# A change to a kernel

A Trainium2 kernel in Tile. Each change is traced through the code before it is run; then its result is given, and at the end why.

## The inputs

From the reference program:

~~~python
D_MODEL = 2048
BATCH = 1
SEQ = 512
DEPTH = 1
GRID_W = 64
MIX_DIM = D_MODEL
CONV_DIM = MIX_DIM // 2
NA_HEADS = 16
NA_HEAD_DIM = 64
NA_DIM = NA_HEADS * NA_HEAD_DIM
CONV_K = 31
WIN_H = 8
WIN_W = 16
IN_COLS = 2 * CONV_DIM + 3 * NA_DIM
D_FF = 5632
FFN_K = 3
EPS = 1e-6
kernel_name = "hybrid_conformer_conv_natten_convffn"
_drawn_inputs = setup_inputs
def setup_inputs(seed: int = 0) -> dict:
    key = jax.random.key(seed)
    ks = jax.random.split(key, 18)
    L = DEPTH
    def nrm(k, shape, scale):
        return jax.random.normal(k, shape, jnp.float32) * scale
    return {
        "x": nrm(ks[0], (BATCH, SEQ, D_MODEL), 1.0),
        "attn_norm_g": 1.0 + nrm(ks[1], (L, D_MODEL), 0.02),
        "w_in": nrm(ks[2], (L, D_MODEL, IN_COLS), D_MODEL ** -0.5),
        "conv_dw_w": nrm(ks[3], (L, CONV_K, CONV_DIM), CONV_K ** -0.5),
        "conv_dw_b": nrm(ks[4], (L, CONV_DIM), 0.02),
        "conv_ln_g": 1.0 + nrm(ks[5], (L, CONV_DIM), 0.02),
        "conv_ln_b": nrm(ks[6], (L, CONV_DIM), 0.02),
        "rpb": nrm(ks[7], (L, NA_HEADS, 2 * WIN_H - 1, 2 * WIN_W - 1), 0.1),
        "conv_out_g": 1.0 + nrm(ks[8], (L, CONV_DIM), 0.02),
        "na_out_g": 1.0 + nrm(ks[9], (L, NA_DIM), 0.02),
        "w_out": nrm(ks[10], (L, MIX_DIM, D_MODEL), MIX_DIM ** -0.5),
        "ffn_norm_g": 1.0 + nrm(ks[11], (L, D_MODEL), 0.02),
        "w_up": nrm(ks[12], (L, D_MODEL, 2 * D_FF), D_MODEL ** -0.5),
        "ffn_dw_w": nrm(ks[13], (L, FFN_K, 2 * D_FF), FFN_K ** -0.5),
        "ffn_dw_b": nrm(ks[14], (L, 2 * D_FF), 0.02),
        "w_down": nrm(ks[15], (L, D_FF, D_MODEL), D_FF ** -0.5),
        "final_norm_g": 1.0 + nrm(ks[16], (D_MODEL,), 0.02),
    }
def setup_inputs(seed=0):
    import zlib
    import numpy as np
    out = dict(_drawn_inputs(seed))
    spreads = {}
    factors = {'conv_dw_b': 2.711,
     'conv_ln_g': 4.234,
     'conv_ln_b': 4.912,
     'conv_out_g': 5.575,
     'na_out_g': 5.259,
     'ffn_norm_g': 5.03,
     'ffn_dw_b': 5.051,
     'final_norm_g': 2.902}
    for name, (base, spread) in spreads.items():
        noise = np.random.default_rng([zlib.crc32(name.encode()), seed]).standard_normal(out[name].shape)
        drawn = base * np.exp(spread * noise) if base else spread * noise
        out[name] = __import__('jax').numpy.asarray(drawn.astype(out[name].dtype))
    for name, factor in factors.items():
        out[name] = (out[name] * factor).astype(out[name].dtype)
    return out
~~~

## The kernel

This version passes the check below. Parts that the changes do not touch are left out, as marked.

~~~python
from contextlib import ExitStack, contextmanager, nullcontext
import numpy as np
import concourse.bass as bass
import concourse.tile as tile
from concourse import mybir
from concourse.masks import make_identity
from concourse._compat import with_exitstack
F32 = mybir.dt.float32
F32R = mybir.dt.float32r
AF = mybir.ActivationFunctionType
ALU = mybir.AluOpType
AX = mybir.AxisListType
P = 128
D = 2048
S = 512
GW = 64
CONV = 1024
HEADS = 16
DH = 64
NA = 1024
CK = 31
WH = 8
WW = 16
FF = 5632
EPS = 1e-6
KD = D // P
NC_ = CONV // P
NP_ = HEADS // 2
NF = FF // P
U = 8
PAD = CK // 2
HG = 8
NB = GW // HG
QUADS = ((1, 2), (3, 4)), ((5, 6), (7, 0))
SLOTS = 3 * DH
TURNS = (((0, 1, 5, 1, 0), (1, 1, 5, 1, 0)), ((0, 0, 0, 1, 1), (1, 0, 0, 2, 1)), ((2, 0, 1, 3, 1), (3, 0, 2, 3, 2)),
         ((4, 0, 4, 2, 3), (5, 1, 0, 2, 5)), ((4, 1, 0, 1, 5), (5, 0, 5, 1, 4)), ((6, 1, 1, 3, 5), (7, 1, 2, 2, 6)))
H = S // 2
NK = NF // 2
KEEP = 4
NT = 75
NR = 9
AHEAD = 3
FAR = 8
NW = 4
WARM = 8
ROWS = 4
SOONER = 100
TAPS = 4
NEG = -1.0e30
TURN = (3, 2, 4, 5, 1, 0, 6)
FIRST = (3, 2, 5, 0)
TURN2 = (3, 0, 4, 1, 2, 6, 5)
Q = D // 2 // S
TAIL = 4
ROW = 2048
ORDER = "aaaaVVqaqaqaqaqqqq"
NORM_AT = 5
LATER = (5, 6)
RA_AFTER = 5
PCOLS = [("g1", KD), ("dww", NC_ * CK), ("dwb", NC_), ("lng", NC_), ("lnb", NC_), ("cog", NC_),
         ("nag", NC_), ("g2", KD), ("fww", 2 * NF * 3), ("fwb", 2 * NF)]
POFF = {}
_o = 0
for _n, _w in PCOLS:
    POFF[_n] = _o
    _o += _w
NPAR = _o
@with_exitstack
def layer(ctx: ExitStack, tc: tile.TileContext, xT, xg, xn, xw, w_0, w_in, w_v, w_out, w_up, w_down, par, tab, g3, out):
    nc = tc.nc
    consts = ctx.enter_context(tc.tile_pool(name="consts", bufs=1))
    wpool = ctx.enter_context(tc.tile_pool(name="w", bufs=3))
    tp = ctx.enter_context(tc.tile_pool(name="t", bufs=NT))
    sm = ctx.enter_context(tc.tile_pool(name="sm", bufs=2))
    dram = ctx.enter_context(tc.tile_pool(name="dram", bufs=1, space=bass.MemoryType.DRAM))
    psm = ctx.enter_context(tc.tile_pool(name="psm", bufs=3, space=bass.MemoryType.PSUM))
    psa = ctx.enter_context(tc.tile_pool(name="psa", bufs=1, space=bass.MemoryType.PSUM))
    @contextmanager
    def shifted(by):
        at = tc.cur_priority
        tc.cur_priority = max(at + by, 0)
        yield
        tc.cur_priority = at + (tc.cur_priority - max(at + by, 0))
    def t2(name, dt=F32):
        return tp.tile([P, S], dt, tag="t2k", name=name)
    def t4(shape, name):
        return wpool.tile(shape, F32, tag="raw", name=name, bufs=NR)
    prm = consts.tile([P, NPAR], F32, name="prm")
    g1 = consts.tile([P, KD], F32, name="g1")
    def pc(name, i):
        o = POFF[name] + i
        return prm[:, o:o + 1]
    ones_r = consts.tile([P, P], F32R, name="ones")
# ... lines 95 to 98 left out
    ps = psm.tile([P, S], F32, tag="mm", name="warm")
    for _ in range(WARM):
        nc.tensor.matmul(ps[:, :P], ones, ones, start=True, stop=True)
    ident = consts.tile([P, P], F32, name="ident")
    make_identity(nc, ident)
    def raw_unit(src, n):
        raw = t4([P, U * P], "raw")
        return raw, nc.sync.dma_start(raw[:, :n], src)
    def parts(raw, n):
        hi = wpool.tile([P, U * P], F32R, tag="whi", name="whi", bufs=NW)
        lo = wpool.tile([P, U * P], F32R, tag="wlo", name="wlo", bufs=NW)
        with tc.issue_after(copies.pop().ins) if copies else nullcontext():
            i = nc.scalar.activation(hi[:, :n], raw[:, :n], AF.Copy)
        j = nc.vector.tensor_sub(lo[:, :n], raw[:, :n], hi[:, :n].bitcast(F32))
        with tc.issue_after(j.ins), shifted(600):
            for _ in range(min(len(taps), TAPS)):
                taps.pop(0)()
        return hi, lo, i, j
    def unit(src, n):
        return parts(raw_unit(src, n)[0], n)[:2]
    tight, taps, copies = [], [], []
    def group(ps, ws, ms, first, last):
        for k, ((hi, _, wk), (mh, ml)) in enumerate(zip(ws, ms)):
            hi = hi[:, wk * P:(wk + 1) * P]
            nc.tensor.matmul(ps, hi, mh, start=first and k == 0, stop=False)
            nc.tensor.matmul(ps, hi, ml, start=False, stop=False)
        for k, ((_, lo, wk), (mh, _)) in enumerate(zip(ws, ms)):
            i = nc.tensor.matmul(ps, lo[:, wk * P:(wk + 1) * P], mh, start=False, stop=last and k == len(ws) - 1)
        return i
    steps, asteps = [], []
    def tick(behind):
        for todo in (steps, asteps):
            while todo:
                try:
                    with tc.issue_after(behind.ins):
                        next(todo[0])
                    break
                except StopIteration:
                    todo.pop(0)
    plan, made = [], []
    def weights():
        at = weights.at
        weights.at += 1
        for i in range(at, min(at + 1 + FAR, len(plan))):
            if i in sums:
                sums.pop(i)()
        while len(made) < min(at + 1 + AHEAD, len(plan)):
            made.append(plan[len(made)]())
        return made[at]
    weights.at = 0
    sums = {}
    A11, A12, A21, A22 = range(4)
    wsum = {c: [dram.tile([P, U * P], F32, name=f"ws{c}_{k}") for k in range(NK)] for c in (1, 2, 4, 6)}
    jobs = [(c, k) for c in (1, 4, 2, 6) for k in range(NK)]
    open_job = []
    def behind(i, ins):
        tc.add_manual_dep(i.ins, ins.ins.name,
                          mybir.DependencyInfo(mybir.DependencyClass.Sync, mybir.DependencyReason.DATA),
                          reason="behind")
    def sum_ahead(ins):
        job = jobs.pop(0) if jobs else None
        if job:
            c, k = job
            a = {1: w_down[k, A22], 2: w_down[k, A21], 4: wsum[1][k], 6: wsum[4][k]}[c]
            behind(nc.gpsimd.dma_start(wsum[c][k], a), ins)
        if open_job:
            c, k = open_job.pop()
            nc.gpsimd.dma_start(wsum[c][k], w_down[k, {1: A21, 2: A11, 4: A11, 6: A12}[c]], accum_op=ALU.add,
                                max_dma_last_dim=ROW)
        if job:
            open_job.append(job)
    def split(src, g, name):
        h, l = t2(name + "h", F32R), t2(name + "l", F32R)
        nc.scalar.activation(h, src, AF.Copy, scale=g)
        nc.vector.scalar_tensor_tensor(l, src, g, h.bitcast(F32), op0=ALU.mult, op1=ALU.subtract)
        return h, l
    def sum_sq(acc, src, first, to=slice(0, S)):
        if first:
            nc.scalar.activation(acc, src, AF.Square)
        else:
            q = t2("sq")[:, to]
            nc.scalar.activation(q, src, AF.Square)
            nc.vector.tensor_add(acc, acc, q)
    def stat():
        if where:
            return psa.tile([P, S], F32, tag="tr", name="st", bufs=2)
        return psa.tile([P, 2, S], F32, tag="sc", name="st")[:, 0]
    where = []
    def root_steps(sums, n, name, bank=None, keep=None):
        v, r, y = (sm.tile([P, S // P], F32, tag="rs" + c, name="rs" + c) for c in "vry")
        h = sm.tile([P, S // P], F32R, tag="rsh", name="rsh")
        nc.vector.tensor_scalar(v, sums, 1.0 / n, EPS, op0=ALU.mult, op1=ALU.add)
        nc.scalar.activation(r, v, AF.Sqrt)
        nc.vector.tensor_mul(y, r, r)
        nc.vector.tensor_add(y, y, v)
        nc.vector.reciprocal(y, y)
        nc.vector.scalar_tensor_tensor(y, y, 2.0, r, op0=ALU.mult, op1=ALU.mult)
        nc.vector.tensor_copy(h, y)
        nc.vector.tensor_sub(v, y, h.bitcast(F32))
        if keep is not None:
            nc.vector.tensor_copy(keep, y)
        dg = [t2("dg", F32R) for _ in range(2)]
        for d, x in zip(dg, (h.bitcast(F32), v)):
            for i in range(S // P):
                nc.vector.tensor_scalar(d[:, i * P:(i + 1) * P], ident, x[:, i:i + 1], None, op0=ALU.mult)
        yield
        ps = bank() if bank else stat()
        for i in range(2):
            nc.tensor.matmul(ps, ones_r, dg[i], start=i == 0, stop=i == 1)
        res = t2(name)
        nc.scalar.activation(res, ps, AF.Copy)
        return res
    def rsqrt_steps(acc, n, name, bank=None):
        ps = stat()
        for i in range(S // P):
            nc.tensor.matmul(ps[:, i:i + 1], acc[:, i * P:(i + 1) * P], ones[:, 0:1], start=True, stop=True)
        return (yield from root_steps(ps[:, :S // P], n, name, bank))
    xs, x1 = [], []
    pin = tc.keep_in_program_order
    def split_x(k, x, g=None):
        h, l = t2("xh", F32R), t2("xl", F32R)
        g = (g1 if g is None else g)[:, k:k + 1]
        pin(nc.scalar.activation(h, x, AF.Copy, scale=g))
        pin(nc.vector.scalar_tensor_tensor(l, x, g, h.bitcast(F32), op0=ALU.mult, op1=ALU.subtract))
        xs.append((h, l))
    def piece(k0, k1):
        n = 3 * (k1 - k0) * P
        raw, i = raw_unit(w_0[:, 3 * k0 * P:3 * k1 * P], n)
        pin(i)
        w = parts(raw, n)
        for i in w[2:]:
            pin(i)
        pieces.append((k0, k1, [w[0]], w[1]))
    squares = sm.tile([P, S // P, 2], F32, tag="ss", name="ss")
    def square(t, i):
        x = t4([P, D // 2], "xn")
        pin(nc.sync.dma_start(x, xn[t * P:(t + 1) * P, i * D // 2:(i + 1) * D // 2]))
        pin(nc.scalar.activation(x, x, AF.Square, accum_out=squares[:, t, i:i + 1]))
    pieces, early = [], []
    todo = [(t, i) for t in range(S // P) for i in range(2)]
    for k in range(ROWS):
        n = 3 * P
        both = t4([P, S + n + KD], "xw")
        m = S + n + (0 if k else KD)
        pin(nc.sync.dma_start(both[:, :m], xw[k][:, :m]))
        x, raw, lo = both[:, :S], both[:, S:S + n], t2("wel", F32R)[:, :n]
        if k:
            split_x(k, x)
            his = [t2("weh", F32R)[:, :n]]
            pin(nc.scalar.activation(his[0], raw, AF.Copy))
        else:
            his = [t2("weh", F32R)[:, :P], t2("weh", F32R)[:, P:n]]
            h, l = t2("xh", F32R), t2("xl", F32R)
            g = both[:, S + n:S + n + 1]
            pin(nc.scalar.activation(h[:, :H], x[:, :H], AF.Copy, scale=g))
            pin(nc.vector.tensor_copy(his[0], raw[:, :P]))
            pin(nc.vector.tensor_scalar(h[:, H:], x[:, H:], g, None, op0=ALU.mult))
            pin(nc.scalar.activation(his[1], raw[:, P:], AF.Copy))
            pin(nc.vector.tensor_copy(g1, both[:, S + n:]))
            pin(nc.vector.scalar_tensor_tensor(l, x, g, h.bitcast(F32), op0=ALU.mult, op1=ALU.subtract))
            xs.append((h, l))
        o = 0
        for h in his:
            to = slice(o, o + h.shape[-1])
            pin(nc.vector.tensor_sub(lo[:, to], raw[:, to], h.bitcast(F32)))
            o = to.stop
        pieces.append((k, k + 1, his, lo))
    for p in range(ROWS // 2, KD // 2):
        x = t4([P, 2 * S], "x")
        pin(nc.sync.dma_start(x, xg[p]))
        for k in range(2):
            split_x(2 * p + k, x[:, k * S:(k + 1) * S])
        piece(2 * p, 2 * p + 2)
        if p > 2:
            square(*todo.pop(0))
    for u in range(2):
        raw, i = raw_unit(w_in[1, :, u * U * P:(u + 1) * U * P], U * P)
        pin(i)
        early.append(raw)
        while len(todo) > 2 * (1 - u):
            square(*todo.pop(0))
    last = pin(nc.sync.dma_start(prm, par))
    for i in range(6):
        plan.append(lambda i=i: parts(early[i - 4], U * P)[:2] if i > 3 else None)
    a_, q_, v_ = iter(range(NC_)), iter(range(NP_)), iter(range(2))
    for step in ORDER:
        if step == "V":
            half = next(v_)
            for u in range(KD // 2):
                plan.append(lambda half=half, u=u: unit(w_v[half, u], U * P))
            continue
        i = next(a_ if step == "a" else q_)
        for n in ((NC_ + i, i) if step == "a" else (2 * NC_ + j * NP_ + i for j in range(2))):
            for u in range(KD // U):
                plan.append(lambda n=n, u=u: unit(w_in[n, :, u * U * P:(u + 1) * U * P], U * P))
    del plan[6:14]
    for half in range(2):
        for d in range(KD):
            plan.append(lambda half=half, d=d: unit(w_out[half, d], U * P))
    rstd, late = [], []
    rstd_t = consts.tile([P, S // P], F32, name="rstdt")
    def stats1():
        for _ in range(2):
            yield
        sums = sm.tile([P, S // P], F32, tag="s1", name="s1")
        nc.vector.tensor_reduce(sums, squares, axis=AX.X, op=ALU.add)
        rstd.append((yield from root_steps(sums, D, "rstd1", keep=rstd_t)))
    steps.append(stats1())
    def project(n):
        ps = psm.tile([P, S], F32, tag="mm", name="pj")
        for u in range(KD // U):
            w = weights()
            m = group(ps, [(*w, k) for k in range(U)], xs[u * U:(u + 1) * U], u == 0, u == KD // U - 1)
            behind_unit(m)
        return ps
    def behind_unit(m):
        tick(m)
        if weights.at > 6 and weights.at % 2:
            sum_ahead(m)
        while late:
            late.pop()()
    vs = []
    def project_v(half):
        if half:
            banks = [psm.tile([P, S], F32, tag="mm", name="pv") for _ in range(3)]
            banks.append(psa.tile([P, S], F32, tag="po", name="pv"))
        else:
            two = psa.tile([P, 2, S], F32, tag="sc", name="pv")
            banks = [psa.tile([P, S], F32, tag="tr", name="pv", bufs=2) for _ in range(2)] + [two[:, 0], two[:, 1]]
        for u in range(KD // 2):
            w = weights()
            last = u == KD // 2 - 1
            todo = [(x, l, k, c) for x, l in ((0, 0), (1, 0), (0, 1)) for k in range(2) for c in range(S // P)]
            if last:
                todo.sort(key=lambda a: a[3])
            for x, l, k, c in todo:
                m = nc.tensor.matmul(banks[c], xs[2 * u + k][x][:, c * P:(c + 1) * P], w[l][:, k * S:(k + 1) * S],
                                     start=u == x == l == k == 0, stop=last and l == k == 1)
            behind_unit(m)
        vs.append([])
        for c, ps in enumerate(banks):
            vs[-1].append(t2("v"))
            if c % 2:
                nc.vector.tensor_scalar(vs[-1][c], ps, rstd_t[:, c:c + 1], None, op0=ALU.mult)
            else:
                nc.scalar.activation(vs[-1][c], ps, AF.Copy, scale=rstd_t[:, c:c + 1])
    def grid(t):
        return t.rearrange("p (r g c) -> p g r c", g=NB, r=WH)
    def blocks(t):
        return t.rearrange("p (g r c) -> p g r c", g=NB, r=WH)
    ys, ypair, gate = [], [], []
    def glu(i):
        pg = gate.pop() if gate else project(NC_ + i)
        pv = project(i)
        late.append(lambda: gated(i, pg, pv))
    def first_glu():
        three = [psa.tile([P, S], F32, tag="tr", name="pj", bufs=2) for _ in range(2)]
        three.append(psm.tile([P, S], F32, tag="mm", name="pj"))
        for n, (k0, k1, his, lo) in enumerate(pieces):
            hi = [h[:, o:o + P] for h in his for o in range(0, h.shape[-1], P)]
            if n > 5:
                weights()
            for k in range(k0, k1):
                for x in range(2):
                    for i, ps in enumerate(three):
                        nc.tensor.matmul(ps, hi[3 * (k - k0) + i], xs[k][x], start=k == x == 0, stop=False)
            for k in range(k0, k1):
                for i, ps in enumerate(three):
                    o = (3 * (k - k0) + i) * P
                    m = nc.tensor.matmul(ps, lo[:, o:o + P], xs[k][0], start=False, stop=k == KD - 1)
            if n > 5:
                tick(m)
        gate.append(three[2])
        gated(0, *three[:2])
    def gated(i, pg, pv):
        g = t2("gate")
        nc.vector.tensor_mul(g, pg, rstd[0])
        nc.scalar.activation(g, g, AF.Sigmoid)
        nc.vector.tensor_mul(g, g, rstd[0])
        h = t2("ch")
        nc.vector.tensor_mul(grid(h), blocks(pv), blocks(g))
        if i % 2 == 0:
            ypair.append(t4([P, 2, S], "y"))
        y = ypair[-1][:, i % 2]
        def tap(j):
            o = POFF["dww"] + i * CK + j
            a, b = max(PAD - j, 0), S + min(PAD - j, 0)
            if j == PAD:
                nc.vector.tensor_scalar(y, h, prm[:, o:o + 1], pc("dwb", i), op0=ALU.mult, op1=ALU.add)
            else:
                nc.vector.scalar_tensor_tensor(y[:, a:b], h[:, a + j - PAD:b + j - PAD], prm[:, o:o + 1], y[:, a:b],
                                               op0=ALU.mult, op1=ALU.add)
        taps.extend(lambda j=j: tap(j) for j in [PAD] + [j for j in range(CK) if j != PAD])
        ys.append(y)
    ma, ra = [], []
    def group_a():
        yield
        while taps:
            yield
        acc = t2("acc")
        nc.vector.tensor_add(acc, ys[0], ys[1])
        for i in range(2, NC_):
            nc.vector.tensor_add(acc, acc, ys[i])
        yield
        ps = psa.tile([P, 2, S], F32, tag="sc", name="st")[:, 0]
        nc.tensor.matmul(ps, ones, acc, start=True, stop=True)
        mu = t2("mu")
        nc.vector.tensor_scalar(mu, ps, 1.0 / CONV, None, op0=ALU.mult)
        acc = t2("acc")
        for i in range(NC_):
            nc.vector.tensor_sub(ys[i], ys[i], mu)
            sum_sq(acc, ys[i], i == 0)
        yield
        yield
        r = yield from rsqrt_steps(acc, CONV, "rln")
        acc = t2("acc")
        for i in range(NC_):
            nc.vector.tensor_mul(ys[i], ys[i], r)
            nc.scalar.activation(ys[i], ys[i], AF.Silu, scale=pc("lng", i), bias=pc("lnb", i))
            ma.append(split(ys[i], pc("cog", i), "ma"))
        for i in range(NC_):
            sum_sq(acc, ys[i], i == 0)
        for _ in range(RA_AFTER):
            yield
        ra.append((yield from rsqrt_steps(acc, CONV, "ra",
                                          lambda: psa.tile([P, S], F32, tag="po", name="st"))))
    mb, rb = [], []
    acc_na = t2("accna")
    def qk(p):
        got = []
        for j, nm in enumerate("qk"):
            ps = project(2 * NC_ + j * NP_ + p)
            got.append(t2(nm))
            nc.vector.tensor_mul(got[-1], ps, rstd[0])
        return got
    def attend(p, q, k):
        hps = [slice(j * DH, (j + 1) * DH) for j in range(2)]
        v, soft = vs[2 * p // NP_], []
        cols = [slice(p % (NP_ // 2) * P + j * DH, p % (NP_ // 2) * P + (j + 1) * DH) for j in range(2)]
        def scores(quad, both, more=False):
            todo = [[], []]
            for i, (odd, even) in enumerate(quad):
                if even:
                    todo[i] += [(odd, 0, odd - 1, 3), (even, 3, even - 1, 3)]
                else:
                    todo[i] += [(odd, 0, odd - 1, 2), (odd, 2, 0, 2), (even, 4, even, 2)]
            order = [(1, 0), (1, 1), (0, 0), (0, 1)] if len(todo[1]) > 2 else [(0, 0), (1, 0), (0, 1), (1, 1)]
            order += [(1, 2)] * (len(todo[1]) > 2)
            for i, n in order:
                b, to, g, w = todo[i][n]
                for j, hp in enumerate(hps):
                    m = nc.tensor.matmul(both[j][hps[i], to * DH:(to + w) * DH], q[hp, b * DH:(b + 1) * DH],
                                         k[hp, g * DH:(g + w) * DH], start=True, stop=True)
                    if more or (i, n, j) != (*order[0], 0):
                        pin(m)
        def softmax(both, tb):
            for j in range(2):
                flat = t2("s")[:, :2 * SLOTS]
                s = flat.rearrange("p (i k) -> p i k", i=2)
                nc.vector.scalar_tensor_tensor(flat, both[j], DH ** -0.5, tb[:, j], op0=ALU.mult, op1=ALU.add)
                nm = sm.tile([P, 2], F32, tag="nm", name="nm")
                nc.vector.tensor_reduce(nm, s, axis=AX.X, op=ALU.max, negate=True)
                su = sm.tile([P, 2], F32, tag="su", name="su")
                for i in range(2):
                    nc.scalar.activation(s[:, i], s[:, i], AF.Exp, bias=nm[:, i:i + 1], accum_out=su[:, i:i + 1])
                nc.vector.reciprocal(su, su)
                for i in range(2):
                    nc.scalar.activation(s[:, i], s[:, i], AF.Copy, scale=su[:, i:i + 1])
                soft.append(flat)
        pts = []
        def turn(two, more):
            for j in range(2):
                s, ps = soft.pop(0), two[j].rearrange("p (h c k) -> p c h k", h=2, c=3)
                for c in range(3):
                    m = nc.tensor.transpose(ps[:, c], s[:, c * P:(c + 1) * P], ident)
                    if more or c or j:
                        pin(m)
        def turned_p(two):
            for ps in two:
                pt = t2("pt")[:, :2 * SLOTS]
                with shifted(-SOONER):
                    i = nc.scalar.activation(pt, ps, AF.Copy)
                pts.append(pt)
            copies[:] = [i]
        def values(po):
            for n, slot in enumerate(TURNS):
                for i, (g, quad, at, w, b) in enumerate(slot):
                    for j in (1, 0):
                        m = nc.tensor.matmul(po[i][hps[j], b * DH:(b + w) * DH], v[g // 2][hps[i], cols[j]],
                                             pts[2 * quad + j][hps[i], at * DH:(at + w) * DH],
                                             start=n == 0, stop=n == len(TURNS) - 1, skip_group_check=True)
                        if (n, i, j) != (0, 0, 1):
                            pin(m)
        tabs = [t4([P, 2, 2 * SLOTS], "tab") for _ in QUADS]
        for n, tb in enumerate(tabs):
            i = nc.sync.dma_start(tb, tab[2 * p:2 * p + 2, :, n * 2 * SLOTS:(n + 1) * 2 * SLOTS]
                                  .rearrange("h p k -> p h k"))
            if p == 0:
                pin(i)
        yield
        def banks(name):
            two = psa.tile([P, 2, S], F32, tag="sc", name=name)
            return [two[:, j, :2 * SLOTS] for j in range(2)] + [
                psa.tile([P, 2 * SLOTS], F32, tag="tr", name=name, bufs=2) for _ in range(2)]
        four = banks("sc")
        scores(QUADS[0], four[:2])
        scores(QUADS[1], four[2:], True)
        softmax(four[:2], tabs[0])
        softmax(four[2:], tabs[1])
        for _ in range(4 if p in LATER else 3):
            yield
        four = banks("trp")
        turn(four[:2], False)
        turn(four[2:], True)
        turned_p(four)
        yield
        two = psa.tile([P, 2, S], F32, tag="sc", name="po")
        po = [two[:, i] for i in range(2)]
        values(po)
        ao = t2("ao")
        nc.scalar.activation(grid(ao), blocks(po[0]), AF.Copy)
        nc.vector.tensor_add(grid(ao), grid(ao), blocks(po[1]))
        mb.append(split(ao, pc("nag", p), "mb"))
        sum_sq(acc_na, ao, p == 0)
        yield
    p, n = -1, 0
    for step in ORDER:
        if step == "a":
            if n < 2:
                with tc.issue_after(last.ins):
                    glu(n) if n else first_glu()
            else:
                glu(n)
            n += 1
            continue
        if step == "V":
            project_v(len(vs))
            continue
        p += 1
        steps.append(attend(p, *qk(p)))
        if p == NORM_AT:
            asteps.append(group_a())
    x2 = []
    for d in range(KD):
        xk = t2("x2")
        nc.sync.dma_start(xk, xT[d // 2][:, d % 2 * S:(d % 2 + 1) * S])
        x2.append(xk)
    def out_half(m, read):
        for d in range(KD):
            w = weights()
            ps = psm.tile([P, S], F32, tag="mm", name="po2")
            i = group(ps, [(*w, k) for k in range(U)], m, True, True)
            tick(i)
            if d % 3 == 0:
                sum_ahead(i)
            read(d, ps)
    wait = []
    def norm_b():
        rb.append((yield from rsqrt_steps(acc_na, NA, "rna")))
    def read_a(d, ps):
        wait.append((d, ps))
        while ra and wait:
            d, ps = wait.pop(0)
            t = t2("oa")
            nc.vector.tensor_mul(t, ps, ra[0])
            nc.vector.tensor_add(x2[d], x2[d], t)
    steps.append(norm_b())
    assert len(ma) == NC_
    out_half(ma, read_a)
    assert not steps and not asteps and not wait
    acc2 = t2("acc2")
    xt = dram.tile([S // P, P, D], F32, name="xt")
    comb = [[] for _ in range(7)]
    def halves(src, c):
        t = t2("xc", F32R)
        nc.scalar.activation(t[:, :H], src, AF.Copy)
        nc.vector.tensor_sub(t[:, H:], src, t[:, :H].bitcast(F32))
        comb[c].append(t)
    def turned(d):
        ps = psa.tile([P, S // P, P], F32, tag="tr", name="trx", bufs=2)
        for t in range(S // P):
            nc.tensor.transpose(ps[:, t, :], x2[d][:, t * P:(t + 1) * P], ident)
        r = t2("xt").rearrange("p (t k) -> p t k", t=S // P)
        nc.scalar.activation(r, ps, AF.Copy, scale=1.0 if d < KD // 2 else -1.0)
        nc.scalar.dma_start(xt[:, :, d * P:(d + 1) * P].rearrange("t p k -> p t k"), r)
    def after(d, ps):
# ... lines 585 to 587 left out
        t = t2("b")
        nc.scalar.activation(t, x2[d], AF.Copy, scale=pc("g2", d))
        bs[d % 2] = t[:, :H], t[:, H:]
        if d % 2 == 0:
# ... lines 592 to 606 left out
        for i in (d - 1, d):
            sum_sq(acc2, x2[i], i == 0)
        for i in (d - 2, d - 1):
            if i >= 0:
                turned(i)
    bs = [None, None]
    rstd2 = []
    fwn = consts.tile([P, 3 * NF], F32, name="fwn")
    nc.vector.tensor_scalar(fwn, prm[:, POFF["fww"] + 3 * NF:POFF["fww"] + 6 * NF], -1.0, None, op0=ALU.mult)
    def stats2():
        rstd2.append((yield from rsqrt_steps(acc2, D, "rstd2")))
        turned(KD - 1)
    def factors(f, at):
        def load(q):
            a["q", q] = raw_unit(w_up[f, q], U * P)[0]
            return a["q", q]
        def summed(c, q1, q2):
            a[c] = raw_unit(w_up[f, q1], U * P)[0]
            nc.gpsimd.dma_start(a[c], w_up[f, q2], accum_op=ALU.add)
        def make(c):
            if c in plain and ("q", plain[c]) not in a:
                load(plain[c])
            if c in plain:
                return a["q", plain[c]]
            if c == 1:
                return a[1]
            if c == 4:
                add(a[2], a[2], load(A22))
            elif c == 6:
                add(a[2], a[2], a["q", A12])
            return a[2]
        a = {}
        plain = {0: A22, 3: A11, 5: A12}
        sums[at + TURN.index(2)] = lambda: summed(2, A21, A11)
        sums[at + TURN.index(1)] = lambda: summed(1, A22, A21)
        return [lambda c=c: parts(make(c), U * P)[:2] for c in TURN]
    add = nc.vector.tensor_add
    for f in range(NF):
        plan.extend(factors(f, len(plan)))
    order2 = [*range(NK - KEEP // 2, NK), *range(NK - KEEP // 2)]
    def unit2(c, k):
        return unit(wsum[c][k] if c in wsum else w_down[k, {0: A22, 3: A11, 5: A12}[c]], U * P)
    for c in TURN2:
        for k in order2:
            plan.append(lambda c=c, k=k: (unit2(c, k), pre.pop(0) if pre else operand(c, k)))
    out_half(mb, after)
    where.append(1)
    steps.append(stats2())
    pa = psa.tile([P, 2, S], F32, tag="sc", name="pu")[:, 0]
    pe = psa.tile([P, S], F32, tag="po", name="pu")
    pd_, pb, pc_ = (psm.tile([P, S], F32, tag="mm", name="pu") for _ in range(3))
    for x in (pe, pd_, pb):
        nc.tensor.matmul(x, comb[3][0][:, :P], comb[3][0], start=True, stop=True)
    def up(f, done):
        def product(c, ps, more):
            hi, lo = wt = weights()
            turns = [(part, n, k) for part, n in ((lo, H), (hi, S))[::-1 if c in FIRST else 1]
                     for k in range(U)]
            if f == 0 and c == 3:
                turns.sort(key=lambda a: a[2])
            for j, (part, n, k) in enumerate(turns):
                i = nc.tensor.matmul(ps[:, :n], part[:, k * P:(k + 1) * P], comb[c][k][:, :n],
                                     start=j == 0 and not more, stop=j == 2 * U - 1, skip_group_check=more)
                if j == 0 and tight:
                    pin(i)
            tick(i)
            done(TURN.index(c), i)
        def copied(to, ps):
            with shifted(-100):
                nc.scalar.activation(to, ps, AF.Copy)
        def folded(to, ps):
            nc.scalar.activation(to, ps[..., H:], AF.Copy)
            add(to, to, ps[..., :H])
        product(3, pa, False)
        tight[:] = [1] * (f > 0)
        copied(pd_, pa)
        product(2, pc_, False)
        w = t2("w")[:, :H]
        folded(w, pc_)
        product(4, pa, True)
        copied(pe, pa)
        product(5, pd_, True)
# ... lines 689 to 694 left out
        by = v.rearrange("p (i t) -> p i t", i=2)
# ... lines 696 to 701 left out
    def conv3(a, n):
        y = t2("uy")
        o = POFF["fww"] + 3 * n
        w, o = (prm, o) if n < NF else (fwn, o - POFF["fww"] - 3 * NF)
        nc.scalar.activation(y, a, AF.Identity, scale=w[:, o + 1:o + 2], bias=pc("fwb", n))
        nc.vector.scalar_tensor_tensor(y[:, 1:], a[:, :S - 1], w[:, o:o + 1], y[:, 1:], op0=ALU.mult, op1=ALU.add)
        nc.vector.scalar_tensor_tensor(y[:, :S - 1], a[:, 1:], w[:, o + 2:o + 3], y[:, :S - 1],
                                       op0=ALU.mult, op1=ALU.add)
        return y
    hs = [None] * NF
    hd = [dram.tile([P, S], F32, name=f"h{f}") for f in range(NF - KEEP)]
# ... lines 713 to 753 left out
    pre = []
    def again(at, i):
        if at in (1, 3):
            pre.extend(operand(TURN2[0], k) for k in order2[len(pre):KEEP // 2 + (at > 1)])
        for _ in range(6):
            if back:
                f = back.pop(0)
                hs[f] = t2("h")
                behind(nc.gpsimd.dma_start(hs[f], hd[f]), i)
    def paced(at, i):
        if at == 3:
            sum_ahead(i)
# ... lines 766 to 769 left out
    def four(first):
        if first:
            b = psa.tile([P, 2, S], F32, tag="sc", name="pd2")
            return [b[:, 0], b[:, 1]] + [psa.tile([P, S], F32, tag="tr", name="pd", bufs=2) for _ in range(2)]
        return [psm.tile([P, S], F32, tag="mm", name="pd") for _ in range(3)] + [psa.tile([P, S], F32, tag="po",
                                                                                         name="pd")]
    def product2(c, ps, more):
        def feed(got, banks, start, stop):
            for kind in range(3):
                for i in banks:
                    t, d = divmod(i, Q)
                    d = slice(d * S, (d + 1) * S)
                    for j, ((wh, wl), h) in enumerate(got):
                        o = H if kind == 1 else 0
                        w = wl if kind == 2 else wh
                        m = nc.tensor.matmul(ps[i], h[:, o + t * P:o + (t + 1) * P], w[:, d],
                                             start=start and not more and kind == 0 and j == 0,
                                             stop=stop and kind == 2 and j == len(got) - 1, skip_group_check=more)
            return m
# ... lines 789 to 797 left out
    def rest(th, dh):
        r = []
        for i in range(2 * Q):
            t, d = divmod(i, Q)
            x = t2("xr")
            o = (Q * dh + d) * S
            nc.sync.dma_start(x, xt[2 * th + t][:, o:o + S])
            r.append(x)
        return r
    gs = []
    def factors3():
        for d in range(2 * Q):
            gs.append(t2("g3"))
            nc.sync.dma_start(gs[d], g3[:, d * S:(d + 1) * S])
            yield
        for g in gs[Q:]:
            nc.vector.tensor_scalar(g, g, -1.0, None, op0=ALU.mult)
            yield
    sq = [sm.tile([P, 2, 2 * Q], F32, tag="sq", name="sq") for _ in range(2)]
    def taken(x, ps):
        for a, b in zip(x, ps):
            add(a, a, b)
            yield
    def ready(x, ps, th, dh, only=range(2 * Q), whole=False, fused=()):
        for i in only:
            t, d = divmod(i, Q)
# ... lines 824 to 834 left out
    def prime(x):
        primed.extend(four(True))
        for a, b in zip(x, primed):
            nc.scalar.activation(b, a, AF.Copy)
            yield
    def all_but_one(th, t):
        m = sm.tile([P, 1], F32, tag="nm", name="rsm")
        nc.vector.tensor_reduce(m, sq[th][:, t, :2 * Q - 1], axis=AX.X, op=ALU.add)
        nc.vector.tensor_scalar(m, m, 1.0 / D, EPS, op0=ALU.mult, op1=ALU.add)
        return m
    def write(th, t, ys, most=None, fused=()):
        most = most or all_but_one(th, t)
        v, r, y = (sm.tile([P, 1], F32, tag="rs" + c, name="rs" + c) for c in "vry")
# ... lines 848 to 853 left out
        for d in range(Q):
            for dh in range(2):
# ... lines 856 to 865 left out
                yield
    def run(c, ps, more):
        for _ in product2(c, ps, more):
            pass
    def then(*g):
        for x in g:
            yield from x
# ... lines 873 to 901 left out
def _cols(a):
    return np.asarray(a).reshape(-1, P).T
def _units(w):
    k, n = w.shape
    return w.reshape(k // P, P, n // P, P).transpose(2, 1, 0, 3).reshape(n // P, P, k)
def kernel(**inputs):
# ... lines 908 to 911 left out
    by = np.arange(S).reshape(WH, NB, HG).transpose(1, 0, 2).reshape(-1)
# ... lines 913 to 937 left out
    tab = np.full((HEADS, P, 2, 6, DH), NEG, rpb.dtype)
    for n, quad in enumerate(QUADS):
# ... lines 940 to 948 left out
    tab = tab.reshape(HEADS, P, -1)
# ... lines 950 to 954 left out
    args = [nc.dram_tensor(f"in_{n}", v.shape, mybir.dt.from_np(v.dtype), kind="ExternalInput").ap()
            for n, v in arrays.items()]
    out = nc.dram_tensor("out_T", (S, D), F32, kind="ExternalOutput").ap()
# ... lines 958 to 962 left out
~~~

## The check

Each version is built for the chip and then run in the instruction-level simulator with its race detector on. The run must end, and the outputs must be finite and agree with the reference within bounds. A version can fail by a data race, a semaphore race, a deadlock, NaN or inf, wrong values, a read of memory that it has not written, or a refusal by the build. The simulator fills memory that was never written with NaN and refuses most reads of bytes that still belong to an earlier tile. Tile gives a tile its slot at its first write; tiles of one tag take their slots in the order in which the code first writes them, while other ready work may be reordered; a deadlock over slots is found when the kernel is built.

## Change 1, to the kernel above

~~~diff
--- before.py
+++ after.py
@@ -54,7 +54,7 @@
 Q = D // 2 // S
 TAIL = 4
 ROW = 2048
-ORDER = "aaaaVVqaqaqaqaqqqq"
+ORDER = "aaaaaVVqaaqaqqqqqq"
 NORM_AT = 5
 LATER = (5, 6)
 RA_AFTER = 5
@@ -131,7 +131,9 @@
             while todo:
                 try:
                     with tc.issue_after(behind.ins):
-                        next(todo[0])
+                        alone = next(todo[0])
+                    if alone:
+                        return
                     break
                 except StopIteration:
                     todo.pop(0)
@@ -182,9 +184,9 @@
     def stat():
         if where:
             return psa.tile([P, S], F32, tag="tr", name="st", bufs=2)
-        return psa.tile([P, 2, S], F32, tag="sc", name="st")[:, 0]
+        return psa.tile([P, S], F32, tag="po", name="st")
     where = []
-    def root_steps(sums, n, name, bank=None, keep=None):
+    def root_steps(sums, n, name, keep=None):
         v, r, y = (sm.tile([P, S // P], F32, tag="rs" + c, name="rs" + c) for c in "vry")
         h = sm.tile([P, S // P], F32R, tag="rsh", name="rsh")
         nc.vector.tensor_scalar(v, sums, 1.0 / n, EPS, op0=ALU.mult, op1=ALU.add)
@@ -202,17 +204,17 @@
             for i in range(S // P):
                 nc.vector.tensor_scalar(d[:, i * P:(i + 1) * P], ident, x[:, i:i + 1], None, op0=ALU.mult)
         yield
-        ps = bank() if bank else stat()
+        ps = stat()
         for i in range(2):
             nc.tensor.matmul(ps, ones_r, dg[i], start=i == 0, stop=i == 1)
         res = t2(name)
         nc.scalar.activation(res, ps, AF.Copy)
         return res
-    def rsqrt_steps(acc, n, name, bank=None):
+    def rsqrt_steps(acc, n, name):
         ps = stat()
         for i in range(S // P):
             nc.tensor.matmul(ps[:, i:i + 1], acc[:, i * P:(i + 1) * P], ones[:, 0:1], start=True, stop=True)
-        return (yield from root_steps(ps[:, :S // P], n, name, bank))
+        return (yield from root_steps(ps[:, :S // P], n, name))
     xs, x1 = [], []
     pin = tc.keep_in_program_order
     def split_x(k, x, g=None):
@@ -312,11 +314,11 @@
             behind_unit(m)
         return ps
     def behind_unit(m):
+        while late:
+            late.pop()()
         tick(m)
         if weights.at > 6 and weights.at % 2:
             sum_ahead(m)
-        while late:
-            late.pop()()
     vs = []
     def project_v(half):
         if half:
@@ -348,9 +350,11 @@
         return t.rearrange("p (g r c) -> p g r c", g=NB, r=WH)
     ys, ypair, gate = [], [], []
     def glu(i):
+        g = []
         pg = gate.pop() if gate else project(NC_ + i)
+        late.append(lambda: g.append(gates(pg)))
         pv = project(i)
-        late.append(lambda: gated(i, pg, pv))
+        late.append(lambda: gated(i, g.pop(), pv))
     def first_glu():
         three = [psa.tile([P, S], F32, tag="tr", name="pj", bufs=2) for _ in range(2)]
         three.append(psm.tile([P, S], F32, tag="mm", name="pj"))
@@ -369,12 +373,14 @@
             if n > 5:
                 tick(m)
         gate.append(three[2])
-        gated(0, *three[:2])
-    def gated(i, pg, pv):
+        gated(0, gates(three[0]), three[1])
+    def gates(pg):
         g = t2("gate")
         nc.vector.tensor_mul(g, pg, rstd[0])
         nc.scalar.activation(g, g, AF.Sigmoid)
         nc.vector.tensor_mul(g, g, rstd[0])
+        return g
+    def gated(i, g, pv):
         h = t2("ch")
         nc.vector.tensor_mul(grid(h), blocks(pv), blocks(g))
         if i % 2 == 0:
@@ -400,7 +406,7 @@
         for i in range(2, NC_):
             nc.vector.tensor_add(acc, acc, ys[i])
         yield
-        ps = psa.tile([P, 2, S], F32, tag="sc", name="st")[:, 0]
+        ps = stat()
         nc.tensor.matmul(ps, ones, acc, start=True, stop=True)
         mu = t2("mu")
         nc.vector.tensor_scalar(mu, ps, 1.0 / CONV, None, op0=ALU.mult)
@@ -420,8 +426,7 @@
             sum_sq(acc, ys[i], i == 0)
         for _ in range(RA_AFTER):
             yield
-        ra.append((yield from rsqrt_steps(acc, CONV, "ra",
-                                          lambda: psa.tile([P, S], F32, tag="po", name="st"))))
+        ra.append((yield from rsqrt_steps(acc, CONV, "ra")))
     mb, rb = [], []
     acc_na = t2("accna")
     def qk(p):
@@ -431,11 +436,14 @@
             got.append(t2(nm))
             nc.vector.tensor_mul(got[-1], ps, rstd[0])
         return got
-    def attend(p, q, k):
-        hps = [slice(j * DH, (j + 1) * DH) for j in range(2)]
-        v, soft = vs[2 * p // NP_], []
-        cols = [slice(p % (NP_ // 2) * P + j * DH, p % (NP_ // 2) * P + (j + 1) * DH) for j in range(2)]
-        def scores(quad, both, more=False):
+    hps = [slice(j * DH, (j + 1) * DH) for j in range(2)]
+    qks = []
+    def attention():
+        def banks(name):
+            two = psa.tile([P, 2, S], F32, tag="sc", name=name)
+            return [two[:, j, :2 * SLOTS] for j in range(2)] + [
+                psa.tile([P, 2 * SLOTS], F32, tag="tr", name=name, bufs=2) for _ in range(2)]
+        def scores(q, k, quad, both, more):
             todo = [[], []]
             for i, (odd, even) in enumerate(quad):
                 if even:
@@ -452,6 +460,7 @@
                     if more or (i, n, j) != (*order[0], 0):
                         pin(m)
         def softmax(both, tb):
+            soft = []
             for j in range(2):
                 flat = t2("s")[:, :2 * SLOTS]
                 s = flat.rearrange("p (i k) -> p i k", i=2)
@@ -465,22 +474,26 @@
                 for i in range(2):
                     nc.scalar.activation(s[:, i], s[:, i], AF.Copy, scale=su[:, i:i + 1])
                 soft.append(flat)
-        pts = []
-        def turn(two, more):
-            for j in range(2):
-                s, ps = soft.pop(0), two[j].rearrange("p (h c k) -> p c h k", h=2, c=3)
+            return soft
+        def turn(soft, four):
+            for n, (s, ps) in enumerate(zip(soft, four)):
+                ps = ps.rearrange("p (h c k) -> p c h k", h=2, c=3)
                 for c in range(3):
                     m = nc.tensor.transpose(ps[:, c], s[:, c * P:(c + 1) * P], ident)
-                    if more or c or j:
+                    if n or c:
                         pin(m)
-        def turned_p(two):
-            for ps in two:
+        def turned_p(four):
+            pts = []
+            for ps in four:
                 pt = t2("pt")[:, :2 * SLOTS]
                 with shifted(-SOONER):
                     i = nc.scalar.activation(pt, ps, AF.Copy)
                 pts.append(pt)
             copies[:] = [i]
-        def values(po):
+            return pts
+        def values(p, pts, po):
+            v = vs[2 * p // NP_]
+            cols = [slice(at, at + DH) for at in (p % (NP_ // 2) * P + j * DH for j in range(2))]
             for n, slot in enumerate(TURNS):
                 for i, (g, quad, at, w, b) in enumerate(slot):
                     for j in (1, 0):
@@ -489,38 +502,39 @@
                                              start=n == 0, stop=n == len(TURNS) - 1, skip_group_check=True)
                         if (n, i, j) != (0, 0, 1):
                             pin(m)
-        tabs = [t4([P, 2, 2 * SLOTS], "tab") for _ in QUADS]
-        for n, tb in enumerate(tabs):
-            i = nc.sync.dma_start(tb, tab[2 * p:2 * p + 2, :, n * 2 * SLOTS:(n + 1) * 2 * SLOTS]
-                                  .rearrange("h p k -> p h k"))
-            if p == 0:
-                pin(i)
-        yield
-        def banks(name):
-            two = psa.tile([P, 2, S], F32, tag="sc", name=name)
-            return [two[:, j, :2 * SLOTS] for j in range(2)] + [
-                psa.tile([P, 2 * SLOTS], F32, tag="tr", name=name, bufs=2) for _ in range(2)]
-        four = banks("sc")
-        scores(QUADS[0], four[:2])
-        scores(QUADS[1], four[2:], True)
-        softmax(four[:2], tabs[0])
-        softmax(four[2:], tabs[1])
-        for _ in range(4 if p in LATER else 3):
-            yield
-        four = banks("trp")
-        turn(four[:2], False)
-        turn(four[2:], True)
-        turned_p(four)
-        yield
-        two = psa.tile([P, 2, S], F32, tag="sc", name="po")
-        po = [two[:, i] for i in range(2)]
-        values(po)
-        ao = t2("ao")
-        nc.scalar.activation(grid(ao), blocks(po[0]), AF.Copy)
-        nc.vector.tensor_add(grid(ao), grid(ao), blocks(po[1]))
-        mb.append(split(ao, pc("nag", p), "mb"))
-        sum_sq(acc_na, ao, p == 0)
-        yield
+        def taken(p, po):
+            ao = t2("ao")
+            nc.scalar.activation(grid(ao), blocks(po[0]), AF.Copy)
+            nc.vector.tensor_add(grid(ao), grid(ao), blocks(po[1]))
+            mb.append(split(ao, pc("nag", p), "mb"))
+            sum_sq(acc_na, ao, p == 0)
+        pts = None
+        for p in range(NP_ + 1):
+            while len(qks) < min(p + 1, NP_):
+                yield
+            if p < NP_:
+                tabs = [t4([P, 2, 2 * SLOTS], "tab") for _ in QUADS]
+                for n, tb in enumerate(tabs):
+                    nc.sync.dma_start(tb, tab[2 * p:2 * p + 2, :, n * 2 * SLOTS:(n + 1) * 2 * SLOTS]
+                                      .rearrange("h p k -> p h k"))
+            yield
+            if p:
+                po = [psa.tile([P, S], F32, tag="po", name="po"), psm.tile([P, S], F32, tag="mm", name="po")]
+                values(p - 1, pts, po)
+            if p < NP_:
+                four = banks("sc")
+                for n, quad in enumerate(QUADS):
+                    scores(*qks[p], quad, four[2 * n:][:2], p or n)
+            if p:
+                taken(p - 1, po)
+            if p == NP_:
+                return
+            soft = [s for n in range(2) for s in softmax(four[2 * n:][:2], tabs[n])]
+            for i in range(4 if p in LATER else 3):
+                yield i == 0
+            four = banks("trp")
+            turn(soft, four)
+            pts = turned_p(four)
     p, n = -1, 0
     for step in ORDER:
         if step == "a":
@@ -535,7 +549,9 @@
             project_v(len(vs))
             continue
         p += 1
-        steps.append(attend(p, *qk(p)))
+        qks.append(qk(p))
+        if p == 0:
+            steps.append(attention())
         if p == NORM_AT:
             asteps.append(group_a())
     x2 = []
~~~

### Trace

1. The hunks in order.
   - `ORDER` is rearranged.
   - `tick` gains `alone` and may return before `asteps`.
   - `stat()` moves from tag `sc` to `po` (psa, one slot).
   - `root_steps` and `rsqrt_steps` lose `bank`.
   - `behind_unit` runs `late` before `tick`.
   - `glu`, `first_glu` and `gated` are split by `gates`.
   - `group_a` uses `stat()` for both its mean and `ra`.
   - `attend` becomes one generator, `attention`, fed by `qks`. Its `po` pair is now one `po` bank and one `mm` bank (psm, three slots).
   - The main loop appends to `qks`.

2. `ORDER` = `aaaaaVVqaaqaqqqqqq` holds a = 5+2+1 = 8, q = 1+1+6 = 8 and V = 2. It still starts with `aa`, so `del plan[6:14]` still removes the entries of glu 0 and glu 1. The plan is built from the same string, so weights match their users.

3. `late` and `gates`: for i=1, `late` holds only the gates closure. It runs in `behind_unit` of `project(1)` at u=0, so `g` has one entry before `g.pop()`. `gated(1, ...)` runs in the first `behind_unit` of the next project. For i=4 that is `project_v(0)`. `rstd[0]` exists after the fourth tick of `first_glu`: two yields, then the `root_steps` yield, then the end. Names and reads close.

4. Taps: each `parts` removes up to 4, and each glu adds 31. After `first_glu` there are 31, and after glu 1 there are 23. At the first V unit there are 64+31 = 95, and after both V steps 35. After q0 there are 19, after a5 3, after a6 19, after q1 34 and after a7 18. After q2 there are 33, q3 17 and q4 1; q5 reaches 0. So `while taps` does not delay `group_a`.

5. Tag `raw` (9 slots): four `y` pairs, two `tab` tiles and one unit being split make 7 in program order. It fits.

6. Tick numbering, with tick 1 the first after `steps.append(attention())`: a5 1-4, a6 5-8, q1 9-12, a7 13-16, q2 17-20, q3 21-24, q4 25-28, q5 29-32, q6 33-36, q7 37-40. `out_half(ma, read_a)` with d=0..15 takes ticks 41-56, one per d.

7. The attention phases:
   - p=0 loads tabs at 1 and scores at 2. It turns at 5, then waits.
   - p=1 loads at 13, scores at 14 and turns at 17. `qks` reaches 3 after tick 20.
   - p=2 loads at 21, scores at 22. p=3 is at 25 and 26, p=4 at 29 and 30, p=5 at 33 and 34.
   - p=5 is in `LATER`, so four yields put its turn and the tabs of p=6 at 38. Scores of p=6 are at 39.
   - p=6 turns at 43, where p=7 loads. Scores of p=7, with `values(6, ...)`, are at 44.
   - p=7 turns at 47, and `values(7, ...)` comes at 48.

   `yield i == 0` makes ticks 34, 39 and 44 return without touching `asteps`.

8. `group_a` is appended after q5. Its yields are one at the start, one after the sum, two after the squares, one in `root_steps`, five for `RA_AFTER` and one in the second `root_steps`. It ends on the twelfth `next`. The sixth fills `ma`. The served ticks are 33, 35, 36, 37, 38, 40, 41, 42, 43, 45, 46, 47. `ma` is complete at tick 40, the last tick before `assert len(ma) == NC_`, so the assert holds.

9. Does `ra` come in time for `read_a`? It is appended at tick 47, which is d=6. Until then `wait.append((d, ps))` keeps each `ps` unread, because `while ra and wait` is false. By the end of d=2 the tiles of d=0, 1 and 2 hold all three `mm` slots. The tile of d=3 cannot be first written until `nc.vector.tensor_mul(t, ps, ra[0])` has read d=0.

10. The same count on the old code gives twelve uninterrupted nexts. Eight fall in q6 and q7, so `ra` comes at d=3, already one `mm` tile beyond three. If `issue_after` binds as a hard edge, that also looks blocked, yet that version passes. The count therefore cannot rest on that edge alone. A tolerant reading, in which the `ra` matmuls may be scheduled ahead of the d=3 matmuls, explains the pass: the old `ra` needed no `mm` bank, and its `po` bank was not contended by attention. The new code has to be tested under that tolerant reading too.

11. Without the edge, can the new `ra` work run ahead of d=3? Its banks come from `psa.tile([P, S], F32, tag="po", name="st")`, at ticks 46 and 47. Earlier in the `po` tag comes the tile of tick 44: `po = [psa.tile([P, S], F32, tag="po", name="po"), psm.tile([P, S], F32, tag="mm", name="po")]`. With one `po` slot, written in code order, the `ra` statistic waits until that tile is finished with.

12. Finishing it needs all the `po[0]` writes of `values(6, ...)`. Each slot of `TURNS` writes `po[0]` for i=0 and `po[1]` for i=1. Every matmul except `(n, i, j) == (0, 0, 1)` is pinned to program order, so from slot 1 on the `po[0]` writes stand behind a `po[1]` write of slot 0. `po[1]` is an `mm` tile that comes after d=3 (tick 44) in the tag's order, hence behind d=0, 1 and 2, none of which is released.

13. The cycle: `mm` slots of d=0..2 wait for `ra`; `ra` waits for the `po` slot; the `po` slot waits for the pinned `values(6, ...)`; that waits for an `mm` slot. With the `issue_after` edges it is shorter still, since the tick 47 matmuls come behind d=6. A miscount of one or two nexts would not help: `ra` would move from d=6 to d=5 or d=4, still after d=2.

14. Remaining places. While projects run, `mm` is safe: `late` now runs before `tick`, so at most the current `ps` and `po[1]` live there, two of three. `project_v(1)` takes three `mm` and the `po` bank before attention exists. `sc` and `tr` tiles of scores are read by `softmax` before `banks("trp")` is written. `values` reads `vs[0]` for p up to 3 and `vs[1]` after, both made before q0. The transposes and products go to PSUM and are read by ScalarE and VectorE, with one PSUM tensor input per VectorE instruction, as the Trainium skill's PSUM page requires.

15. Weighing: names, shapes and operands close, and the assert on `ma` holds with no tick to spare. The fault is slot starvation of `mm`: three `alone` returns delay `ra` to d=6, while attention now needs both an `mm` and the `po` bank in between. It does not depend on timing, and the build should meet it before any simulation. The remaining doubt is step 10, where the old count shows the builder to be more tolerant than the strict reading. The forecast is a deadlock over slots.

Verdict before the run: it deadlocks (chance of passing: 8 in 100).

### Result

The version deadlocked.

~~~text
DeadlockException: Deadlock detected!
Tile po2_4335 (needed by I-4336, InstMatmult from kernel.py::123) is waiting for a slot of tag 'mm' of pool 'psm' (bufs=3); all of that tag's slots are held by po2_4213, po2_4246, po2_4277.
Tile whi_4461 (needed by I-4463, InstActivation from kernel.py::111) is waiting for a slot of tag 'whi' (without tag= or offset=, a tile's tag is its name) of pool 'w' (bufs=4); all of that tag's slots are held by whi_4209, whi_4242, whi_4273, whi_4331.
Tile raw_4836 (needed by I-4837, InstDMACopy from kernel.py::106) is waiting for a slot of tag 'raw' (without tag= or offset=, a tile's tag is its name) of pool 'w' (bufs=9); all of that tag's slots are held by raw_4459, raw_4490, raw_4548, raw_4630, raw_4727, raw_4766, raw_4802, tab_4325, tab_4326.
If the tiles on a line above must be live at the same time, raise bufs= for their tag or give some of them another tag.
  line 974, in kernel: with tile.TileContext(nc) as tc:
~~~

## Trying a fix

Steps 9 and 13 found it: `po2_4213`, `po2_4246` and `po2_4277` are d=0, 1 and 2, and `po2_4335` is d=3, lacking an `mm` slot. `ra` must arrive by d=2. Shortening `RA_AFTER` supplies that and keeps the `alone` ticks and the bank pairing.

~~~diff
--- before.py
+++ after.py
@@ -58,5 +58,5 @@
 NORM_AT = 5
 LATER = (5, 6)
-RA_AFTER = 5
+RA_AFTER = 2
 PCOLS = [("g1", KD), ("dww", NC_ * CK), ("dwb", NC_), ("lng", NC_), ("lnb", NC_), ("cog", NC_),
          ("nag", NC_), ("g2", KD), ("fww", 2 * NF * 3), ("fwb", 2 * NF)]
~~~

With two waits `group_a` ends on its ninth `next`: ticks 33, 35, 36, 37, 38, 40, 41, 42, 43. Tick 43 is d=2, so `read_a` frees all three `mm` slots before d=3 and before `values(6, ...)` takes one at tick 44. `ma` still fills at tick 40. There is no tick to spare, since tick 44 is skipped. The main risk is a second fault, hidden so far, in the rewritten attention. Chance of passing: 83 in 100.

The patched version passed the check.

The pass confirms that `ra` now arrives soon enough for `read_a`. It does not test "must arrive by d=2": by step 10's count the first kernel has `ra` at d=3 and passes, so d=2 is enough but not shown to be necessary. The patch cures the fault and gives up three of the five waits before the last statistic of `group_a`. Lowering `NORM_AT` is another place, not run; nor was the patched version run on a chip.

## Why change 1 failed

The deciding rule, that the tiles of a tag share its fixed slots and are first written in code order, comes from the section on the check and from the message. Before the change no tick was withheld from `group_a`, and the banks of its statistics stood behind no tile that needed an `mm` slot.

On a chip. The build stops while the instructions are being ordered, so no program exists and nothing reaches a chip.

The trace in hindsight. Steps 7 to 9 decided it, and their counts hold. Steps 11 to 13 supply the `po` and `mm` link that keeps `ra` from moving ahead. Step 10's "tolerant reading" is a guess about the builder: the old count does give `ra` at d=3, and no result shows why that version passes. The failure settles that no such tolerance saves d=6, and the patched version, with `ra` at d=2 by count, does not need one. Step 5's count is not contradicted: `raw` fills in the stalled state, and the patched version passes with the same nine slots.

To carry over. When a change lets a stepped generator skip turns or start later, recount the tick at which its result appears against the slots that hold unread tiles until then, and check whether its own tiles queue behind a tile that needs those slots.
